# A change to a kernel

A Trainium2 kernel in raw Bass. Each change is traced through the code before it is run; then its result is given, and at the end why.

## The inputs

From the reference program:

~~~python
D_MODEL = 1024
BATCH = 1
SEQ = 256
DEPTH = 2
D_FF = 2816
GDN_HEADS = 8
GDN_DK = 128
GDN_DV = 128
GDN_CONV = 4
CHUNK = 64
CNV_CH = 1024
CNV_K = 31
W_Q = GDN_HEADS * GDN_DK
W_K = GDN_HEADS * GDN_DK
W_V = GDN_HEADS * GDN_DV
W_Z = GDN_HEADS * GDN_DV
W_BETA = GDN_HEADS
W_A = GDN_HEADS
W_GLU = 2 * CNV_CH
W_GATE = 2 * D_MODEL
SPLITS = [int(s) for s in np.cumsum([W_Q + W_K + W_V, W_Z, W_BETA, W_A, W_GLU])]
P_IN = W_Q + W_K + W_V + W_Z + W_BETA + W_A + W_GLU + W_GATE
RMS_EPS = 1e-6
LN_EPS = 1e-5
DEPTH_2 = 1
MLSTM_HEADS = 4
MLSTM_HEAD_DIM = 256
MLSTM_WIDTH = MLSTM_HEADS * MLSTM_HEAD_DIM
MLSTM_CHUNK = 128
N_GATE_COLS = 4 * MLSTM_HEADS
LRU_WIDTH = D_MODEL
LRU_BLOCKS = 8
LRU_BLOCK_DIM = LRU_WIDTH // LRU_BLOCKS
LRU_C = 8.0
CONV_WIDTH = 4
CONV_PAD = (2, 1)
PEER_HEADS = 8
PEER_N_KEYS = 128
PEER_N_EXPERTS = PEER_N_KEYS * PEER_N_KEYS
PEER_QUERY_DIM = 256
PEER_HALF = PEER_QUERY_DIM // 2
PEER_TOPK = 16
PEER_TOKEN_BLOCK = 128
EPS = 1e-6
def setup_inputs(seed=0):
    out = dict(first_inputs(seed))
    for name, value in second_inputs(seed + 1).items():
        if name != "x":
            out[name + "_2"] = value
    return out
def setup_inputs(seed=0):
    import zlib
    import numpy as np
    out = dict(_drawn_inputs(seed))
    spreads = {}
    factors = {'ffn1_norm_post': 2.688,
     'gdn_norm_w': 2.934,
     'ffn2_norm_pre': 3.137,
     'ffn2_norm_post': 4.137,
     'norm1_g_2': 3.819,
     'mlstm_conv_b_2': 5.119,
     'mlstm_norm_g_2': 50.59,
     'lru_b_r_2': 22.921,
     'lru_b_i_2': 8.0,
     'norm2_g_2': 22.379,
     'final_norm_g_2': 7.942}
    for name, (base, spread) in spreads.items():
        noise = np.random.default_rng([zlib.crc32(name.encode()), seed]).standard_normal(out[name].shape)
        drawn = base * np.exp(spread * noise) if base else spread * noise
        out[name] = __import__('jax').numpy.asarray(drawn.astype(out[name].dtype))
    for name, factor in factors.items():
        out[name] = (out[name] * factor).astype(out[name].dtype)
    return out
~~~

## The kernel

This version passes the check below. Parts that the changes do not touch are left out, as marked.

~~~python
from itertools import islice
import numpy as np
import concourse.bass as bass
from concourse import mybir
F32 = mybir.dt.float32
F32R = mybir.dt.float32r
I32 = mybir.dt.int32
U32 = mybir.dt.uint32
ALU = mybir.AluOpType
ACT = mybir.ActivationFunctionType
AX = mybir.AxisListType
P = 128
NT = 256
KT = 8
LAYERS = 2
D_FF = 2816
FF = D_FF // 256
RMS_EPS, LN_EPS = 1e-6, 1e-5
# ... lines 19 to 25 stand in the diff
        self.sem, self.unit, self.n, self.value, self.counted = nc.alloc_semaphore(name), unit, 0, {}, False
    def by(self, ins, *key):
        self.n += self.unit
        assert self.value.get(key, None if self.counted else self.n) == self.n, key
        self.value[key] = self.n
        ins.then_inc(self.sem, self.unit)
    def at(self, *key):
        return self.sem, self.value[key] if self.counted else 0
class Waits:
    def __init__(self, eng):
        self.eng, self.passed = eng, {}
    def wait_ge(self, sem, value):
        if self.passed.get(sem.num, 0) < value:
            self.eng.wait_ge(sem, value)
            self.passed[sem.num] = value
class Unemitted:
    def __getattr__(self, name):
        return self.nothing
    def nothing(self, *args, **kw):
        return self
class Signals:
    def __init__(self, nc):
        self.all = []
        def s(name, unit=1):
            self.all.append(Signal(nc, name, unit))
            return self.all[-1]
        self.loaded = [s(f"weights_loaded{i}", 16) for i in range(SLOTS)]
        self.high, self.low = s("weights_high"), s("weights_low")
        self.rest = s("weights_rest_by_pool")
        self.used = s("weights_used")
        self.x_high, self.x_low = s("operand_high"), s("operand_low")
        self.out_act, self.out_dve = s("block_out_by_act"), s("block_out_by_dve")
        self.params, self.x_in, self.lru_w_in, self.stored = (
            s(n, 16) for n in ("params_in", "x_in", "lru_weights_in", "last_rows"))
        self.const_pool, self.const_dve = s("constants_by_pool"), s("constants_by_dve")
        self.turned, self.turned_out, self.columns = s("turned"), s("turned_out"), s("param_columns")
        self.squared, self.gathered, self.summed, self.std, self.inverse = (
            s(n) for n in ("norm_squared", "norm_gathered", "norm_summed", "norm_root", "norm_inverse"))
        self.squares_added, self.diagonal, self.row, self.gained = s("norm_squares_added"), s("norm_diagonal"), s("norm_row"), s("norm_branch_gained")
        self.scaled, self.added_pool, self.added_dve = s("norm_scaled"), s("residual_by_pool"), s("residual_by_dve")
        self.gate_scaled, self.silu_scaled = s("ffn_gate_scaled"), s("ffn_silu_scaled")
        self.silu, self.product, self.product_high, self.product_low, self.y_bank = (
            s(n) for n in ("ffn_silu", "ffn_product", "ffn_product_high", "ffn_product_low", "y_bank_full"))
        self.heads_pe, self.heads_act, self.heads_dve = s("head_logits"), s("head_beta"), s("head_decay")
        self.heads_pool = s("head_weights_apart")
        self.glu_act, self.glu_dve, self.tap = s("glu_gate"), s("glu_product"), s("conv_tap")
        self.ln_pe, self.ln_act, self.ln_dve = s("layernorm_sums"), s("layernorm_act"), s("layernorm_dve")
        self.gate, self.qkv_silu, self.centred = s("gate_sigmoid"), s("qkv_silu"), s("conv_centre_tap")
        self.delta_pe, self.delta_act, self.delta_dve = s("delta_products"), s("delta_copies"), s("delta_steps")
        self.branch, self.branch_pool = s("branch_added"), s("lru_branch_gated")
        self.gates_pe, self.gates_act, self.gates_dve = s("mlstm_logits"), s("mlstm_exp"), s("mlstm_decay")
        self.lru_pe, self.lru_act, self.lru_dve = s("lru_products"), s("lru_act"), s("lru_steps")
        self.mlstm_pe, self.mlstm_act, self.mlstm_dve = s("mlstm_products"), s("mlstm_act"), s("mlstm_steps")
        self.score_pe, self.score_act, self.score_dve = s("score_products"), s("scores_out"), s("scores_ready")
        self.choose, self.exp, self.counting = s("choose_step"), s("softmax_exp"), s("counting_made")
        self.u_in = [s(f"u_row_in{i}", 16) for i in range(U_ROWS)]
        self.v_in = [s(f"v_row_in{i}", 16) for i in range(V_ROWS)]
        self.dotted, self.gelu, self.weighed, self.diag, self.summed_v, self.taken = (
            s(n) for n in ("u_dotted", "expert_gelu", "expert_weighed", "diagonals", "expert_sum", "expert_sum_added"))
        self.added_v = s("v_row_weighed_and_added")
        self.last_act, self.last_dve = s("last_norm_act"), s("last_norm_dve")
class Engines:
    def __init__(self, nc, emit):
        none = Unemitted()
        self.tensor, self.scalar, self.vector, self.gpsimd, self.sync = (
            (nc.tensor, nc.scalar, nc.vector, nc.gpsimd, nc.sync) if emit else (none,) * 5)
        self.pe, self.act, self.dve, self.pool, self.sp = (
            Waits(e) for e in (self.tensor, self.scalar, self.vector, self.gpsimd, self.sync))
        self.free = [[] for _ in range(8)]
    def bank_free(self, b):
        for sem, value in self.free[b]:
            self.pe.wait_ge(sem, value)
FFN_ORDER = [("gate", 0), ("up", 0), ("gate", 1), ("out", 0), ("up", 1)]
for _j in range(2, FF - 1):
    FFN_ORDER += [("gate", _j), ("out", _j - 1), ("up", _j)]
FFN_ORDER += [("gate", FF - 1), ("up", FF - 1), ("out", FF - 2), ("out", FF - 1)]
class Ring:
    def __init__(self):
        self.first, self.n = {}, 0
        for l in range(LAYERS):
            self.stage(("ffn1", l), len(FFN_ORDER))
            for name, n in (("glu", 8), ("qkv", 12), ("z", 4), ("gates", 8), ("cnv_o", 4), ("gdn_o", 4), ("mix_o", 4)):
                self.stage((name, l), n)
            self.stage(("ffn2", l), len(FFN_ORDER))
        for name, n in (("xl", 4), ("lru_gate", 4), ("xm", 8), ("merge", 8), ("mlstm", 3), ("branch_l", 4), ("branch_m", 4),
                        ("w_out", 4), ("sub_keys", 1), ("peer_q", 8)):
            self.stage((name, 2), n)
    def stage(self, key, n):
        self.first[key] = self.n
        self.n += n
RING = Ring()
def columns(w, layer, col):
    return w[layer:layer + 1, :, col:col + 256].rearrange("o (k p) c -> p (o k) c", p=P)
def wide(t):
    return t[:, :, :].rearrange("p (k q) c -> p k (q c)", k=2)
def flat(t):
    return t.rearrange("p a n -> p (a n)")
def pairs_of(i):
    return slice(2 * i, 2 * i + 2)
def halves(t):
    return [t[:, :, q * P:(q + 1) * P] for q in range(2)]
class Pair:
    def __init__(self, hi, lo):
        self.hi, self.lo = hi, lo
class LayerParams:
    NORMS = ["ffn1_norm_pre", "ffn1_norm_post", "mix_norm_pre", "mix_norm_post", "ffn2_norm_pre", "ffn2_norm_post",
             "cnv_dw_b", "cnv_ln_g", "cnv_ln_b", "cnv_b_o"]
    def __init__(self, sb, l):
        self.cols = sb(f"param_cols{l}", [P, 97])
        self.gdn_w = sb(f"gdn_conv_cols{l}", [P, 4 * 24])
        self.dw_w = sb(f"cnv_dw_cols{l}", [P, 31 * KT])
        self.w_ab = sb(f"w_beta_a{l}", [P, KT, 16])
        self.head = sb(f"head_params{l}", [8, 4])
    def gain(self, i):
        return self.cols[:, 8 * i:8 * i + 8]
class Memory:
    GLU_A, GLU_G, QKV, Z, GATES, TILES = 0, 8, 16, 40, 48, 64
    XM, O, XL, LRU_GATE, MERGE, LRU_X, LRU_F = 0, 8, 16, 24, 32, 48, 56
# ... lines 144 to 150 stand in the diff
        self.raw = [sb(f"weights{s}", [P, KT, 256]) for s in range(SLOTS)]
        at = lambda name, tiles, address: nc.alloc_sbuf_tensor_at(name, [P, tiles, NT], F32R, offset=address)
        tile = NT * 4
        self.low = [at(f"weights_low{s}", KT, self.ring_at + s * KT * tile) for s in range(SLOTS)]
        self.ones, self.ident, self.upto, self.from_ = (sb(n, [P, P]) for n in ("ones", "ident", "mask_s_le_t", "mask_s_ge_t"))
        self.level = sb("level_masks", [P, 7, P])
        self.beyond = sb("mask_beyond", [P, P])
        self.onehot = sb("onehot_columns", [P, 16, 16])
        self.pick = sb("row_pickers", [16, 16, P])
        self.x = sb("residual", [P, KT, NT])
        branch_at = self.next_address()
        self.y = sb("branch", [P, KT, NT])
        self.stat_ = sb("stat", [P, NT])
        self.eps = sb("rms_eps", [P, 16])
        self.inverse = sb("inverse_columns", [P, 2])
        self.stat = self.stat_[:, :]
        proj_at = self.next_address()
        self.proj = sb("proj", [P, self.TILES, NT])
        self.high = [at(f"weights_high{s}", KT, proj_at + (8 + s * KT) * tile) for s in range(HIGHS)]
        self.conv_at = self.next_address()
        self.conv = sb("gdn_conv", [P, 24, NT])
        self.w_heads = self.conv[:, 20:24, :].rearrange("p a n -> p (a n)")[:, 0:KT * 100].rearrange("p (k c) -> p k c", k=KT)
        conv_at = self.conv_at
        self.late_high = [at(f"weights_late_high{i}", KT, conv_at + (16 - 8 * i) * tile) for i in range(2)]
        operand_at = self.next_address()
        self.operand, self.spare = (sb(n, [P, KT, NT]) for n in ("operand", "spare"))
        self.split_x = Pair(at("operand_hi", KT, operand_at), at("operand_lo", KT, operand_at + KT * tile))
        self.split_merged = Pair(at("merged_hi", KT, proj_at), at("merged_lo", KT, branch_at))
        self.silu = sb("ffn_silu", [P, 2, NT])
        gated_at = self.next_address()
        self.gated = sb("ffn_gated", [P, 2, NT])
        self.split_gated = [Pair(at("ffn_gated_hi", 2, gated_at), at("ffn_gated_lo", 2, proj_at + 40 * tile)),
                            Pair(at("ffn_last_gated_hi", 2, proj_at + 42 * tile), at("ffn_last_gated_lo", 2, proj_at + 44 * tile))]
        self.rows = sb("param_rows", [P, 4, P])
        self.layer = [LayerParams(sb, l) for l in range(LAYERS)]
        self.block_w, self.block_ab = self.layer[0].dw_w[:, 0:152], self.layer[0].w_ab
        self.softplus_tmp = sb("softplus_tmp", [P, 2, 16])
        self.hrow = sb("head_rows", [8, 6, NT])
        self.tok = sb("token_cols", [P, 2, 4, 8])
        self.k_norm = sb("k_norms", [P, 2, 3, 8])
        self.q2 = [sb(f"q_decayed{g}", [P, 4, P]) for g in range(2)]
        self.norm16 = sb("row_norms", [16, NT])
        eight = lambda t, a: t[:, a:a + 4, :].rearrange("p a (b n) -> p (a b) n", b=2)
        names = ["D", "A", "KB", "T", "TT", "QK", "VB", "KX"]
        homes = [[(self.proj, 16 + 4 * g), (self.y, 4 * g), (self.proj, 8 + 4 * g), (self.proj, 4 * g), (self.spare, 4 * g),
                  (self.operand, 4 * g), (self.proj, 24 + 4 * g), (self.proj, 32 + 4 * g)] for g in range(2)]
        self.delta = [{n: eight(*at) for n, at in zip(names, home)} for home in homes]
        self.bias = sb("gate_bias", [4, 4])
        self.grow = self.hrow[0:4, :, :]
        self.cum = self.q2[0][0:4, :, :].rearrange("p a n -> p (a n)").rearrange("p (d n) -> p d n", d=2)
        self.lru_w = [self.proj[:, t:t + 8, :].rearrange("p a n -> p (a n)").rearrange("p (j e) -> p j e", e=P)
                      for t in (self.MERGE, self.MERGE + 8)]
        self.c_cols = sb("c_by_token", [P, 2, 2, 4])
        self.lam = sb("lru_decay", [P, 2, 16])
    def sb(self, name, shape, dt=F32):
        return self.nc.alloc_sbuf_tensor(name, shape, dt)
    def next_address(self):
        return (self.nc.sbuf_base + 31) // 32 * 32
    def two(self, b):
        return self.bank[b][:, :].rearrange("p (a n) -> p a n", a=2)
    def four(self, b):
        return self.bank[b][:, :].rearrange("p (j n) -> p j n", j=4)
class PeerMemory:
    def __init__(self, m):
        G = GROUP
        rows = flat(m.proj[:, :, :]).rearrange("p (s d) -> p s d", s=2 * G)
        first = RING.first["peer_q", 2]
        late = [(flat(m.raw[(first + j) % SLOTS][:, 4 * i:4 * i + 4, :]), first + j) for j in range(2, HEADS) for i in range(2)]
        self.u = [(rows[:, s, :], None) for s in range(G)] + late[0:4]
        self.v = [(rows[:, G + s, :], None) for s in range(G)] + late[4:12]
        self.v += [(flat(m.operand[:, 0:4, :]), first + HEADS - 1)]
        self.gain = flat(m.operand[:, 4:8, :])
        self.keys = flat(m.y[:, :, :]).rearrange("p (j n) -> p j n", n=P)
        self.q = [m.silu, m.gated]
        self.h_tok = m.upper[:, :].rearrange("p (t d) -> p t d", t=2)
        self.scratch, self.x_tok = (flat(a[:, :, :]).rearrange("p (t d) -> p t d", t=2) for a in (m.spare, m.y))
        diag = flat(m.x[:, :, :]).rearrange("p (s n) -> p s n", n=P)
        self.diag = [diag[:, p * G:(p + 1) * G, :] for p in range(2)]
        self.scores = flat(m.conv[:, 0:16, :]).rearrange("p (j n) -> p j n", n=P)
        self.scores_of = lambda h: self.scores.rearrange("p (t j) n -> p t j n", t=2)[:, :, 2 * h:2 * h + 2, :]
# ... lines 231 to 233 left out
        tables, at = flat(m.conv[:, 20:22, :]), [0]
# ... lines 235 to 241 left out
        self.half, self.half_i, self.row = ([table(16, dt) for _ in range(2)] for dt in (F32, U32, F32))
        self.index, self.gate = ([table(16, dt) for _ in range(3)] for dt in (U32, F32))
        self.sum, self.inv = table(1), table(1)
        self.counting, self.counting_i = table(16), table(16, I32)
        self.dots, self.acts, self.weights = ([table(G) for _ in range(2)] for _ in range(3))
        self.ss = table(4)
def sync_load(X, m, S, b, src, dst=None):
# ... lines 249 to 263 left out
def scalar_round(X, m, S, b, high, read_by=None):
# ... lines 265 to 294 left out
def scalar_out_round(X, m, S, l, i, halves_=(0, 1)):
# ... lines 296 to 300 left out
def vector_out_rest(X, m, S, l, i, halves_=(0, 1)):
# ... lines 302 to 318 left out
def tensor_three(X, out, w_hi, w_lo, x_hi, x_lo, start, stop, skip=False):
# ... lines 320 to 323 left out
def tensor_split_block(X, m, S, b, high, low, x, ready=(), bank=None):
    bank = b % BANKS if bank is None else bank
# ... lines 326 to 335 left out
def tensor_mix_blocks(X, m, S, l, name, n, taken, ready=()):
    first = RING.first[name, l]
# ... lines 338 to 342 left out
def tensor_blocks(X, m, S, stage, n, x, out, ready=()):
    first = RING.first[stage]
# ... lines 345 to 352 left out
    first = RING.first[stage]
# ... lines 354 to 375 left out
    S.const_pool.by(g.affine_select(out=m.pick[:, :, :], in_=m.pick[:, :, :], compare_op=ALU.is_equal, fill=0.0,
                                    base=0, pattern=[[-1, 16], [0, P]], channel_multiplier=1), "masks")
    g.iota(xor, pattern=[[1, P]], base=0, channel_multiplier=0)
    S.const_pool.by(g.iota(srow, pattern=[[0, P]], base=0, channel_multiplier=1), "iota")
# ... lines 380 to 398 left out
def tensor_input(X, m, S):
# ... lines 400 to 402 left out
    for k in range(KT):
        b = k % 4
        X.bank_free(b)
        for half in range(2):
            ins = t.transpose(m.bank[b][:, half * P:(half + 1) * P], x_rows(m)[:, half, k * P:(k + 1) * P], m.ident[:, :])
        S.turned.by(ins, "x", k)
        X.free[b] = [S.turned_out.at("x", k)]
# ... lines 410 to 413 left out
def sync_layer_params(X, m, S, io, l):
# ... lines 415 to 422 left out
    for i, name in enumerate(L.NORMS):
        load(m.rows[8 * i:8 * i + 8, 0, :], one(io[name]))
    load(m.rows[80:96, 0, :], one(io["cnv_pw1_b"]))
    load(m.rows[96:97, 0, :], one(io["gdn_norm_w"]))
    load(m.rows[0:96, 1, :], taps(io["gdn_conv_w"][l:l + 1, :, :]))
    load(m.rows[0:128, 2, :], taps(io["cnv_dw_w"][l:l + 1, 0:16, :]))
    load(m.rows[0:120, 3, :], taps(io["cnv_dw_w"][l:l + 1, 16:31, :]))
    load(L.head[:, 0:1], io["gdn_a_log"][l:l + 1, :].rearrange("o h -> h o"))
    S.params.by(sp.dma_start(L.head[:, 1:2], io["gdn_dt_bias"][l:l + 1, :].rearrange("o h -> h o")), l, "last")
def sync_block_params(X, m, S, io):
    sp = X.sync
    rows = lambda a: a[0:1].rearrange("o (k c) -> (o k) c", c=P) if len(a.shape) == 2 else a[0:1].rearrange("o t (k c) -> (o t k) c", c=P)
# ... lines 435 to 437 left out
    for i, group in enumerate((("norm1_g_2", "mlstm_conv_w_2", "mlstm_conv_b_2", "mlstm_norm_g_2", "lru_conv_w_2",
                                "lru_conv_b_2", "norm2_g_2"), ("lru_b_r_2", "lru_b_i_2", "lru_lambda_2"))):
        at = 0
        for name in group:
            r = rows(io[name])
            load(m.rows[at:at + r.shape[0], i, :], r)
# ... lines 444 to 447 left out
    S.params.by(sp.dma_start(m.bias[:, 3:4], io["b_gates_2"][0:1, 12:16].rearrange("o h -> h o")), 2, "last")
def param_rows(m, l):
    if l < LAYERS:
        L = m.layer[l]
        return [(97, L.cols[:, :]), (96, L.gdn_w[:, :]), (128, L.dw_w[:, 0:128]), (120, L.dw_w[:, 128:248])]
    return [(104, m.block_w[:, 0:104]), (48, m.block_w[:, 104:152])]
def tensor_params(X, m, S, l):
    t = X.tensor
    X.pe.wait_ge(*S.params.at(l, "last"))
    every = param_rows(m, l)
    for i, (n, cols) in enumerate(every):
        X.bank_free(4 + i)
        ins = t.transpose(m.bank[4 + i][:, 0:n], m.rows[0:n, i, :], m.ident[0:n, 0:n])
# ... lines 461 to 466 left out
        ins = v.tensor_copy(cols, m.bank[4 + i][:, 0:n])
# ... lines 468 to 481 left out
def tensor_square_columns(X, m, tiles, bank, first, last):
    for c in range(2):
        for k in range(2):
            ins = X.tensor.matmul(m.bank[bank][:, c:c + 1], tiles[:, k, c * P:(c + 1) * P], m.ones[:, 0:1],
                                  start=first and c == 0 and k == 0, stop=last and k == 1, skip_group_check=True)
# ... lines 487 to 491 left out
    ins = tensor_square_columns(X, m, m.operand[:, pairs_of(i), :], bank, i == 0, i == 3)
    if i == 3:
        S.summed.by(ins, n)
def tensor_spread_inverse(X, m, S, n, bank):
    for c in range(2):
        X.pe.wait_ge(*S.diagonal.at(n, c))
        ins = X.tensor.matmul(m.bank[bank][:, NT + c * P:NT + (c + 1) * P], m.ones[:, :], m.stat[:, c * P:(c + 1) * P],
                              start=True, stop=True)
    S.row.by(ins, n)
    X.free[bank] = [S.scaled.at(n, 3)]
# ... lines 502 to 504 left out
def vector_column_root(X, m, S, n):
# ... lines 506 to 510 left out
    X.dve.wait_ge(*S.row.at(n))
# ... lines 512 to 520 left out
def vector_scale_two(X, m, S, n, i, src, gain, out, row):
    for q, k in enumerate((2 * i, 2 * i + 1)):
        ins = X.vector.scalar_tensor_tensor(out=out[:, k, :], in0=src(i)[:, q, :], scalar=gain[:, k:k + 1], in1=row,
# ... lines 524 to 531 left out
        ins = X.scalar.activation(m.y[:, k, :], y_tiles(m)(i)[:, q, :], ACT.Copy, scale=gain[:, k:k + 1])
# ... lines 533 to 550 left out
        ins = X.tensor.matmul(m.bank[3][:, 0:NT], m.ones[:, :], m.y[:, q, :], start=(q == 0), stop=(q == 1))
    S.summed.by(ins, n)
    X.free[3] = [S.std.at(n)]
# ... lines 554 to 643 left out
def sync_ffn(X, m, S, stage, l, w_in, w_out, blocks=range(len(FFN_ORDER))):
# ... lines 645 to 656 left out
def tensor_ffn(X, m, S, stage, ready):
    w, first = X.pe, RING.first[stage]
    for i, (what, j) in enumerate(FFN_ORDER):
# ... lines 660 to 673 left out
        last = j == FF - 1
        for c, k in [(c, k) for c in range(KT) for k in range(2)] if last else [(c, k) for k in range(2) for c in range(KT)]:
            at = slice(c * P, (c + 1) * P)
            ins = tensor_three(X, m.bank[4 + c // 2][:, c % 2 * NT:(c % 2 + 1) * NT], hi[:, k, at], lo[:, k, at], x.hi[:, k, :],
                               x.lo[:, k, :], j == 0 and k == 0 and c % 2 == 0, last and k == 1, skip=True)
            if last and k == 1 and c in (1, 3, 5):
                S.y_bank.by(ins, stage, c // 2)
        S.used.by(ins, b)
def scalar_ffn(X, m, S, stage):
    a, w, first = X.scalar, X.act, RING.first[stage]
    for i, (what, j) in enumerate(FFN_ORDER):
# ... lines 685 to 690 left out
        elif what == "up":
            w.wait_ge(*S.product.at(stage, j))
            if 0 < j < FF - 1:
                w.wait_ge(*S.used.at(first + FFN_ORDER.index(("out", j - 1))))
            S.product_high.by(a.copy(gated_of(m, j).hi[:, :, :], m.silu[:, :, :]), stage, j)
def vector_ffn(X, m, S, stage):
    v, w, first = X.vector, X.dve, RING.first[stage]
# ... lines 698 to 720 left out
    step.by(v.scalar_tensor_tensor(out=a, in0=x, scalar=-1.0, in1=x, op0=ALU.mult, op1=ALU.max), n, "abs")
# ... lines 722 to 733 left out
        step.by(v.scalar_tensor_tensor(out=out, in0=out, scalar=2.0 / (2 * k + 1), in1=b, op0=ALU.add, op1=ALU.mult), n, k)
    w.wait_ge(*step.at(n, 1))
    step.by(v.scalar_tensor_tensor(out=out, in0=out, scalar=2.0, in1=a, op0=ALU.add, op1=ALU.mult), n, 0)
    w.wait_ge(*step.at(n, 0))
    step.by(v.scalar_tensor_tensor(out=out, in0=x, scalar=0.0, in1=out, op0=ALU.max, op1=ALU.add), n, "softplus")
def scalar_softplus(X, step, exp, n, a):
    X.act.wait_ge(*step.at(n, "abs"))
    exp.by(X.scalar.activation(a, a, ACT.Exp, scale=-1.0), n, "exp")
def vector_depthwise(X, S, n, src, dst, weight, taps, centre, tiles, bias=None, piece=None):
    v, w, done = X.vector, X.dve, 0
    order = [centre] + [k for k in range(taps) if k != centre]
    for at, k in enumerate(order):
        s = k - centre
        for c in tiles:
# ... lines 748 to 750 left out
            if k == centre:
                ins = v.tensor_scalar(dst(c), src(c), weight(k, c), None, ALU.mult) if bias is None else \
                    v.tensor_scalar(dst(c), src(c), weight(k, c), bias(c), ALU.mult, ALU.add)
            else:
                to, frm = (slice(-s, NT), slice(0, NT + s)) if s < 0 else (slice(0, NT - s), slice(s, NT))
                w.wait_ge(*S.tap.at(n, at - 1, c))
                ins = v.scalar_tensor_tensor(out=dst(c)[:, to], in0=src(c)[:, frm], scalar=weight(k, c),
                                             in1=dst(c)[:, to], op0=ALU.mult, op1=ALU.add)
            S.tap.by(ins, n, at, c)
def tensor_head_sums(X, m, signal, key, squares, n_rows, bank, per_row=1):
    n = n_rows * per_row
    for i in range(n):
        ins = X.tensor.matmul(m.bank[bank][0:n_rows, 0:NT], m.onehot[:, i // per_row, 0:n_rows], squares(i),
                              start=(i == 0), stop=(i == n - 1))
    signal.by(ins, *key)
def vector_head_sums(X, m, signal, key, summed, out, bank, eps, scale=1.0):
# ... lines 767 to 770 left out
def spread_row(X, m, bank, half, rows, n_rows, j):
    return X.tensor.matmul(m.bank[bank][:, half * NT:(half + 1) * NT], m.pick[0:n_rows, j, :], rows, start=True, stop=True)
# ... lines 773 to 782 left out
        S.glu_dve.by(v.scalar_tensor_tensor(out=proj[:, m.GLU_G + k, :], in0=proj[:, m.GLU_A + k, :], scalar=L.cols[:, 80 + k:81 + k],
                                            in1=proj[:, m.GLU_G + k, :], op0=ALU.add, op1=ALU.mult), l, k)
def vector_conformer_taps(X, m, S, l):
    v, w, L, last = X.vector, X.dve, m.layer[l], 30
    w.wait_ge(*S.glu_dve.at(l, KT - 1))
    w.wait_ge(*S.heads_act.at(l, "beta"))
    weight = lambda k, c: L.dw_w[:, 8 * k + c:8 * k + c + 1]
    glu = lambda c: m.proj[:, m.GLU_G + c, :]
    acc = lambda c: m.bank[4 + c // 2][:, c % 2 * NT:(c % 2 + 1) * NT]
    for at, k in enumerate(range(last - 1, -1, -1)):
        s = last - k
        for c in range(KT):
            bias = L.cols[:, 48 + c:49 + c]
            if at == 0:
                v.tensor_copy(acc(c)[:, 0:1], bias)
                ins = v.tensor_scalar(acc(c)[:, s:NT], glu(c)[:, 0:NT - s], weight(k, c), bias, ALU.mult, ALU.add)
            else:
                w.wait_ge(*S.tap.at(("cnv", l), at - 1, c))
                ins = v.scalar_tensor_tensor(out=acc(c)[:, s:NT], in0=glu(c)[:, 0:NT - s], scalar=weight(k, c), in1=acc(c)[:, s:NT],
# ... lines 802 to 804 left out
    for c in range(KT):
        w.wait_ge(*S.tap.at(("cnv", l), last - 1, c))
        S.tap.by(v.scalar_tensor_tensor(out=m.proj[:, m.GLU_A + c, :], in0=glu(c), scalar=weight(last, c), in1=acc(c),
                                        op0=ALU.mult, op1=ALU.add), ("cnv", l), last, c)
# ... lines 809 to 818 left out
        X.free[3] = [S.ln_act.at(l, "mean") if name == "mean" else S.ln_dve.at(l, "variance")]
# ... lines 820 to 859 left out
        ins = X.scalar.mul(m.conv[:, c, :], m.two(b % BANKS)[:, q, :], m.layer[l].gdn_w[:, 72 + c:73 + c])
# ... lines 861 to 874 left out
def pool_head_weights(X, m, S, l):
# ... lines 876 to 880 left out
    w.wait_ge(*S.params.at(l, "last"))
    src, n = (m.layer[l].w_ab, 8) if l < LAYERS else (m.block_ab, 4)
    for i in range(16 // n):
        ins = g.tensor_copy(m.w_heads[:, :, 32 * i:32 * i + n], src[:, :, n * i:n * i + n])
# ... lines 885 to 892 left out
        ins = t.matmul(m.bank[4][0:40, 0:NT], m.w_heads[:, k, 0:40], m.y[:, k, :], start=(k == 0), stop=(k == KT - 1))
    S.heads_pe.by(ins, l, "logits")
    X.free[4] = [S.heads_act.at(l, "beta"), S.heads_dve.at(l, "a_logit")]
def scalar_head_scalars(X, m, S, l):
# ... lines 897 to 899 left out
    w.wait_ge(*S.params.at(l, "last"))
# ... lines 901 to 916 left out
        at = slice(c * P, (c + 1) * P)
# ... lines 918 to 926 left out
    X.free[5] = [S.heads_dve.at(l, "tokens")]
# ... lines 928 to 940 left out
        self.W, self.S, self.V = ([B["T"][:, 0:4, :] for B in m.delta], [B["T"][:, 4:8, :] for B in m.delta],
                                  [B["A"] for B in m.delta])
# ... lines 943 to 950 left out
        ins = X.tensor.matmul(out[:, j, :], lhsT(j), rhs(j), start=True, stop=True)
# ... lines 952 to 956 left out
        ins = X.tensor.transpose(m.four(b)[:, j, :], m.conv[:, 8 * i + 4 * g + j, c * P:(c + 1) * P], m.ident[:, :])
    S.delta_pe.by(ins, l, "by_token", g, c, i)
    X.free[b] = [S.delta_act.at(l, "by_token", g, c, i)]
# ... lines 960 to 966 left out
        ins = X.scalar.activation(dst[:, 4 * c + j, :], m.four(b)[:, j, :], ACT.Copy, scale=f)
    S.delta_act.by(ins, l, "by_token", g, c, i)
def tensor_head_rows(X, m, S, l, g, b0, row, what, taken):
    for i in range(4):
        if i % 2 == 0:
            X.bank_free(b0 + i // 2)
        ins = spread_row(X, m, b0 + i // 2, i % 2, m.hrow[:, row, :], 8, 4 * g + i)
    S.delta_pe.by(ins, l, what, g)
    X.free[b0] = X.free[b0 + 1] = taken
# ... lines 976 to 980 left out
    X.free[b] = [S.delta_dve.at(l, "A", g, c)]
# ... lines 982 to 991 left out
        ins = X.tensor.transpose(m.bank[3][0:8, NT + c * P:NT + (c + 1) * P], m.k_norm[:, c, 1, :], m.ident[:, :])
    S.delta_pe.by(ins, l, "rk_rows")
    X.free[3] = [S.delta_dve.at(l, "b_rows")]
# ... lines 995 to 1042 left out
def vector_diff(X, m, S, l, g):
    v, tok, D = X.vector, m.tok, m.delta[g]["D"]
    X.dve.wait_ge(*S.delta_pe.at(l, "G_rows", g))
    for i in range(4):
        h = 4 * g + i
        G = m.bank[4 + i // 2][:, (i % 2) * NT:(i % 2 + 1) * NT]
# ... lines 1049 to 1051 left out
        ins = v.tensor_tensor(tok[:, 0, 2, h:h + 1], G[:, P - 1:P], m.k_norm[:, 0, 2, h:h + 1], ALU.subtract)
# ... lines 1053 to 1057 left out
        ins = X.vector.tensor_tensor(B["KB"].rearrange("p (h c) n -> p h (c n)", c=2)[:, pairs_of(i), :],
                                     m.conv[:, 8 + 4 * g + 2 * i:8 + 4 * g + 2 * i + 2, :], m.two(6 + i), ALU.mult)
# ... lines 1060 to 1081 left out
    V.by(v.scalar_tensor_tensor(out=m.k_norm[:, :, 2, :], in0=m.k_norm[:, :, 0, :], scalar=0.5, in1=m.tok[:, :, 1, :], op0=ALU.mult,
                                op1=ALU.add), l, "G_k")
# ... lines 1084 to 1111 left out
def tensor_delta(X, m, S, l):
# ... lines 1113 to 1121 left out
        X.free[b] = [V.at(l, "T", 0, g, c)]
# ... lines 1123 to 1127 left out
        X.free[b] = [V.at(l, "QK", g, c)]
# ... lines 1129 to 1198 left out
    X.free[6] = [V.at(l, "o_norms", "mean")]
    tensor_keep_going(X, m, 12)
    w.wait_ge(*A.at(l, "o_root"))
    for i in range(4):
        X.bank_free(4 + i)
        for half in range(2):
            ins = spread_row(X, m, 4 + i, half, m.norm16[0:8, :], 8, 2 * i + half)
# ... lines 1206 to 1247 left out
    V.by(v.scalar_tensor_tensor(out=m.norm16[0:8, :], in0=m.bank[6][0:8, 0:NT], scalar=1.0 / P, in1=m.hrow[:, 5, :], op0=ALU.mult,
                                op1=ALU.add), l, "o_norms", "mean")
# ... lines 1250 to 1311 left out
def tensor_mixer(X, m, S, l):
# ... lines 1313 to 1333 left out
    X.free[3] = [S.delta_dve.at(l, "q_sums")]
    early = tensor_delta_inputs(X, m, S, l)
    for _ in tensor_blocks(X, m, S, ("cnv_o", l), 4, m.proj[:, m.GLU_A:m.GLU_A + 8, :], S.out_dve, [S.ln_act.at(l, "silu", i) for i in range(4)]):
        next(early)
# ... lines 1338 to 1386 left out
def vector_mixer(X, m, S, l):
# ... lines 1388 to 1398 left out
    norm, early = vector_layernorm(X, m, S, l), vector_delta_inputs(X, m, S, l)
    next(norm)
    next(early)
    next(norm)
    next(early)
    w.wait_ge(*S.gate.at(l, 0))
    for b in range(4):
# ... lines 1406 to 1412 left out
        next(early)
# ... lines 1414 to 1440 left out
def vector_mlstm_gates(X, m, S):
    v, w, R, cum, V = X.vector, X.dve, m.grow, m.cum, S.gates_dve
    w.wait_ge(*S.params.at(2, "last"))
# ... lines 1444 to 1591 left out
def tensor_mlstm_weigh(X, m, S, h, d):
# ... lines 1593 to 1606 left out
    S.mlstm_pe.by(t.matmul(m.bank[2 + d][:, NT:2 * NT], m.pick[0:4, h, :], m.grow[:, 2 + d, :], start=True, stop=True), "rows", h, d)
# ... lines 1608 to 1728 left out
def vector_mlstm_weigh(X, m, S, h, d):
    v, w, V, sb = X.vector, X.dve, S.mlstm_dve, h % 2
    e, span = mlstm_e(m, h, d), SPANS[d]
    w.wait_ge(*S.mlstm_pe.at("rows", h, d))
# ... lines 1733 to 1738 left out
    for t in range(2):
        diag = slice(t * P, (t + 1) * P)
        ins = v.tensor_tensor(e[:, t, diag], e[:, t, diag], (m.upto if d == 0 else m.from_)[:, :], ALU.mult)
# ... lines 1742 to 1852 left out
HEAD_TURNS = [(t, h) for t in range(2) for h in range(HEADS)]
QUARTERS = [(t, half) for t in range(2) for half in range(2)]
# ... lines 1855 to 1863 left out
def tensor_sub_keys(X, m, S, turns):
    b = RING.first["sub_keys", 2]
    X.pe.wait_ge(*S.loaded[b % SLOTS].at(b))
    for i in turns:
# ... lines 1868 to 1871 left out
        X.free[4 + i] = [S.score_act.at("keys", i)]
def scalar_sub_keys(X, m, S, K):
    for i in range(4):
        X.act.wait_ge(*(S.used.at(RING.first["sub_keys", 2]) if i == 3 else S.score_pe.at("keys", i)))
        S.score_act.by(X.scalar.copy(K.keys[:, 4 * i:4 * i + 4, :], m.four(4 + i)), "keys", i)
def tensor_turn_quarter(X, m, S, name, src, n, b):
    half, q = QUARTERS[n]
    X.bank_free(b)
    for k in range(4):
        ins = X.tensor.transpose(m.bank[b][:, k * P:(k + 1) * P], src[:, 4 * q + k, half * P:(half + 1) * P], m.ident[:, :])
    S.score_pe.by(ins, name, n)
    X.free[b] = [S.score_act.at(name, n)] if name == "x" else []
def scalar_turn_quarter(X, m, S, name, rows, n, b):
    half, q = QUARTERS[n]
    X.act.wait_ge(*S.score_pe.at(name, n))
    S.score_act.by(X.scalar.copy(rows[:, half, q * 512:q * 512 + 512], m.bank[b][:, :]), name, n)
def tensor_head_scores(X, m, S, K, h):
# ... lines 1889 to 1891 left out
    X.pe.wait_ge(*S.score_act.at("keys", 3))
    for half in range(2):
        for s in range(2):
            ins = X.tensor.matmul(m.four(b)[:, 2 * half + s, :], K.q[h % 2][:, s, half * P:(half + 1) * P], K.keys[:, 2 * h + s, :],
                                  start=True, stop=True)
    S.score_pe.by(ins, "scores", h)
    X.free[b] = [S.score_act.at("scores", h)]
def scalar_head_scores(X, m, S, K, h):
    X.act.wait_ge(*S.score_pe.at("scores", h))
    S.score_act.by(X.scalar.copy(K.scores_of(h), m.bank[3][:, :].rearrange("p (t j n) -> p t j n", t=2, j=2)), "scores", h)
# ... lines 1902 to 1911 left out
def scalar_scores(X, m, S, K):
    first = RING.first["peer_q", 2]
    for h in range(HEADS):
        if h >= 2:
            X.act.wait_ge(*S.score_pe.at("scores", h - 2))
        scalar_take_block(X, m, S, first + h, K.q[h % 2][:, :, :])
        if h != 1:
            scalar_head_scores(X, m, S, K, max(h - 1, 0))
        if h == 2:
            scalar_choose(X, m, S, K, 0)
        if h == 3:
            scalar_gelu(X, m, S, K, 0)
        if h == 4:
            scalar_choose(X, m, S, K, 1)
        if h == 6:
            scalar_gelu(X, m, S, K, 1)
    scalar_head_scores(X, m, S, K, HEADS - 1)
    for n in range(4):
        scalar_turn_quarter(X, m, S, "x", K.x_tok, n, n)
def pool_counting(X, m, S, K):
    X.pool.wait_ge(*S.used.at(RING.first["w_out", 2]))
    S.counting.by(X.gpsimd.iota(K.counting_i, pattern=[[1, 16]], base=0, channel_multiplier=0), "made")
def vector_counting(X, m, S, K):
    X.dve.wait_ge(*S.counting.at("made"))
    S.score_dve.by(X.vector.tensor_copy(K.counting, K.counting_i), "counting")
    X.dve.wait_ge(*S.score_dve.at("counting"))
def vector_best16(X, step, lists, top, top_i):
    v, last = X.vector, len(lists) - 1
    for at in (0, 8):
        for j, x in enumerate(lists):
            ins = v.max(top[j][:, at:at + 8], x)
        yield from step(ins)
        for j, x in enumerate(lists):
            ins = v.max_index(top_i[j][:, at:at + 8], top[j][:, at:at + 8], x)
        yield from step(ins)
        if at == 0:
            for j, x in enumerate(lists):
                ins = v.match_replace(x, top[j][:, 0:8], x, LOWEST)
            yield from step(ins)
def vector_choose(X, m, S, K, n):
    v, w, p = X.vector, X.dve, n % 3
    half, h = HEAD_TURNS[n]
    taken = [0]
    def step(ins):
        i = taken[0]
        taken[0] += 1
        S.choose.by(ins, n, i)
        yield
        w.wait_ge(*S.choose.at(n, i))
    w.wait_ge(*S.score_act.at("scores", h))
    yield from step(v.tensor_copy(K.lists, K.scores[:, 2 * n:2 * n + 2, :]))
    yield from vector_best16(X, step, [K.lists[:, s, :] for s in range(2)], [K.top[:, s, :] for s in range(2)],
                             [K.top_i[:, s, :] for s in range(2)])
    rows = lambda a: a.unsqueeze(2).to_broadcast([P, 16, 16])
    cols = lambda a: a.unsqueeze(1).to_broadcast([P, 16, 16])
    v.tensor_copy(K.top_f, K.top_i)
    yield from step(v.tensor_tensor(K.pairs.rearrange("p (a b) -> p a b", a=16), rows(K.top[:, 0, :]), cols(K.top[:, 1, :]), ALU.add))
    yield from vector_best16(X, step, [K.pairs], [K.best], [K.pos])
    v.tensor_scalar(K.half_i[0], K.pos, 4, None, ALU.logical_shift_right)
    yield from step(v.tensor_scalar(K.half_i[1], K.pos, 15, None, ALU.bitwise_and))
    v.tensor_copy(K.half[0], K.half_i[0])
    yield from step(v.tensor_copy(K.half[1], K.half_i[1]))
    for i in range(2):
        yield from step(v.tensor_tensor(K.match, rows(K.half[i]), cols(K.counting), ALU.is_equal))
        yield from step(v.tensor_tensor(K.match, K.match, cols(K.top_f[:, i, :]), ALU.mult))
        yield from step(v.tensor_reduce(K.row[i], K.match, AX.X, ALU.add))
    yield from step(v.scalar_tensor_tensor(out=K.row[0], in0=K.row[0], scalar=float(KEYS), in1=K.row[1], op0=ALU.mult, op1=ALU.add))
    S.choose.by(v.tensor_copy(K.index[p], K.row[0]), n, "chosen")
    S.choose.by(v.tensor_scalar(K.gate[p], K.best, K.best[:, 0:1], None, ALU.subtract), n, "logits")
def vector_gate(X, m, S, K, n):
    v, w, p = X.vector, X.dve, n % 3
    w.wait_ge(*S.exp.at(n))
    S.choose.by(v.reciprocal(K.inv, K.sum), n, "over")
    w.wait_ge(*S.choose.at(n, "over"))
    S.choose.by(v.tensor_scalar(K.gate[p], K.gate[p], K.inv, None, ALU.mult), n, "gate")
def scalar_choose(X, m, S, K, n):
    p = n % 3
    X.act.wait_ge(*S.choose.at(n, "logits"))
    S.exp.by(X.scalar.activation(K.gate[p], K.gate[p], ACT.Exp, accum_out=K.sum), n)
def row_of(r):
# ... lines 1992 to 1999 stand in the diff
    for s in range(GROUP):
        r = i * GROUP + s
        home, block = homes[r % len(homes)]
        if r >= len(homes):
            X.pool.wait_ge(*done(S, *row_of(r - len(homes))))
        elif block is not None:
            X.pool.wait_ge(*S.used.at(block))
        at = bass.IndirectOffsetOnAxis(ap=K.index[n % 3][:, p * GROUP + s:p * GROUP + s + 1], axis=0)
        landed[r % len(homes)].by(X.gpsimd.indirect_dma_start(out=home, out_offset=None, in_=table, in_offset=at), r)
def vector_dot(X, m, S, K, i, s):
    n, p, r = i // 2, i % 2, i * GROUP + s
    u = K.u[r % len(K.u)][0]
    X.dve.wait_ge(*S.u_in[r % len(K.u)].at(r))
    if i >= 2:
        X.dve.wait_ge(*S.gelu.at(i - 2))
    S.dotted.by(X.vector.tensor_tensor_reduce(out=u, in0=u, in1=K.h_tok[:, n // HEADS, :], scale=1.0, scalar=0.0,
                                              op0=ALU.mult, op1=ALU.add, accum_out=K.dots[p][:, s:s + 1]), i, s)
def vector_weigh(X, m, S, K, i):
    n, p = divmod(i, 2)
# ... lines 2019 to 2047 stand in the diff
    if i >= 2:
        X.act.wait_ge(*S.weighed.at(i - 2))
    S.gelu.by(X.scalar.activation(K.acts[i % 2], K.dots[i % 2], ACT.Gelu), i)
def scalar_diagonals(X, m, S, K, i):
# ... lines 2052 to 2072 stand in the diff
def pool_experts(X, m, S, K, io):
    for i in range(GROUPS + 1):
        if i < GROUPS:
            pool_rows(X, m, S, K, i, K.u, S.u_in, u_row_done, io["peer_u_2"][0])
        if i:
            pool_rows(X, m, S, K, i - 1, K.v, S.v_in, v_row_done, io["peer_v_2"][0])
HALF_DONE = HALF + 2
CHOICES = len(HEAD_TURNS)
def vector_experts(X, m, S, K):
    for _ in vector_choose(X, m, S, K, 0):
        pass
    X.dve.wait_ge(*S.score_pe.at("h", 3))
    choice = vector_choose(X, m, S, K, 1)
    for i in range(GROUPS):
        if i % 2 and i // 2 + 2 < CHOICES:
            choice = vector_choose(X, m, S, K, i // 2 + 2)
        for s in range(GROUP):
            vector_dot(X, m, S, K, i, s)
            if s == 4 and i == 0:
                vector_gate(X, m, S, K, 0)
            if s == 4 and i % 2 and i // 2 + 1 < CHOICES:
# ... lines 2094 to 2114 stand in the diff
        if i >= 2:
            scalar_gelu(X, m, S, K, i)
        if i and i % 2 == 0 and i // 2 + 1 < CHOICES:
            scalar_choose(X, m, S, K, i // 2 + 1)
        if i == HALF_DONE:
            scalar_last_norm(X, m, S, K, 0)
        if i == GROUPS - 1:
            scalar_sqrt_table(X, m, 11)
        scalar_diagonals(X, m, S, K, i)
def tensor_experts(X, m, S, K):
    for i in range(GROUPS):
        tensor_group(X, m, S, K, i)
def scalar_last_norm(X, m, S, K, t):
    a, w = X.scalar, X.act
    w.wait_ge(*S.taken.at(t))
    S.last_act.by(a.activation(K.scratch[:, t, :], K.x_tok[:, t, :], ACT.Square, accum_out=K.ss[:, 2 * t:2 * t + 1]), t, "squares")
    r = K.ss[:, 2 * t + 1:2 * t + 2]
    w.wait_ge(*S.last_dve.at(t, "inverse"))
    S.last_act.by(a.activation(r, r, ACT.Sqrt), t, "root")
def vector_last_norm(X, m, S, K, t):
    v, w = X.vector, X.dve
    w.wait_ge(*S.x_in.at("gain"))
    r, x = K.ss[:, 2 * t + 1:2 * t + 2], K.x_tok[:, t, :]
    w.wait_ge(*S.last_act.at(t, "squares"))
    S.last_dve.by(v.tensor_scalar(r, K.ss[:, 2 * t:2 * t + 1], 1.0 / (KT * P), RMS_EPS, ALU.mult, ALU.add), t, "mean")
    w.wait_ge(*S.last_dve.at(t, "mean"))
    S.last_dve.by(v.reciprocal(r, r), t, "inverse")
    w.wait_ge(*S.last_act.at(t, "root"))
    S.last_dve.by(v.scalar_tensor_tensor(out=x, in0=x, scalar=r, in1=K.gain, op0=ALU.mult, op1=ALU.mult), t, "out")
def sync_store(X, m, S, K, io):
    for t in range(2):
        X.sp.wait_ge(*S.last_dve.at(t, "out"))
        S.stored.by(X.sync.dma_start(io["out"][0, t * P:(t + 1) * P, :], K.x_tok[:, t, :]), t)
    X.sp.wait_ge(*S.stored.at(1))
def sync_program(X, m, S, K, io):
    sync_input(X, m, S, io)
    sync_ffn(X, m, S, ("ffn1", 0), 0, io["ffn1_w_in"], io["ffn1_w_out"], range(AHEAD))
    sync_layer_params(X, m, S, io, 0)
    for l in range(LAYERS):
        sync_ffn(X, m, S, ("ffn1", l), l, io["ffn1_w_in"], io["ffn1_w_out"], range(0 if l else AHEAD, len(FFN_ORDER)))
        sync_mixer(X, m, S, io, l)
        if l + 1 < LAYERS:
            sync_layer_params(X, m, S, io, l + 1)
        else:
            sync_block_params(X, m, S, io)
        sync_ffn(X, m, S, ("ffn2", l), l, io["ffn2_w_in"], io["ffn2_w_out"])
    sync_block(X, m, S, io)
    sync_scores(X, m, S, K, io)
    sync_store(X, m, S, K, io)
def tensor_program(X, m, S, K):
    tensor_input(X, m, S)
    tensor_params(X, m, S, 0)
    for l in range(LAYERS):
        tensor_keep_going(X, m, 6 if l else 8)
        tensor_ffn(X, m, S, ("ffn1", l), split_at(S, ("pre1", l)))
        tensor_post_norm(X, m, S, ("post1", l), 10)
        tensor_pre_norm(X, m, S, ("mix", l))
        tensor_mixer(X, m, S, l)
        tensor_post_norm(X, m, S, ("post", l), 22)
        tensor_params(X, m, S, l + 1)
        tensor_keep_going(X, m, 6)
        tensor_ffn(X, m, S, ("ffn2", l), split_at(S, ("pre2", l)))
        tensor_post_norm(X, m, S, ("post2", l), 22 if l + 1 < LAYERS else 10)
    tensor_pre_norm(X, m, S, "norm1")
    tensor_block_two(X, m, S)
    tensor_pair_columns(X, m, S, "norm2", 2, 3)
    tensor_sub_keys(X, m, S, (0, 1))
    tensor_pair_columns(X, m, S, "norm2", 3, 3)
    tensor_sub_keys(X, m, S, (2, 3))
    tensor_spread_inverse(X, m, S, "norm2", 3)
    tensor_keep_going(X, m, 6)
    tensor_scores(X, m, S, K)
    tensor_experts(X, m, S, K)
def x_ready_at(S, l):
    return added_at(S, ("post2", l - 1)) if l else [S.turned_out.at("x", 2 * i + 1) for i in range(4)]
def scalar_program(X, m, S, K):
    scalar_input(X, m, S)
    X.act.wait_ge(*S.const_pool.at("eps"))
    scalar_sqrt_table(X, m, 0)
    for l in range(LAYERS):
# ... lines 2195 to 2296 left out
~~~

## The check

Each version is built for the chip and then run in the instruction-level simulator with its race detector on. The run must end, and the outputs must be finite and agree with the reference within bounds. A version can fail by a data race, a semaphore race, a deadlock, NaN or inf, wrong values, a read of memory that it has not written, or a refusal by the build. The simulator fills memory that was never written with NaN and refuses most reads of bytes that still belong to an earlier tile.

## Change 1, to the kernel above

~~~diff
--- before.py
+++ after.py
@@ -19,7 +19,7 @@
 LOWEST = -3.0e38
 SLOTS, BANKS, HIGHS, AHEAD = 6, 3, 4, 2
 GROUP, U_ROWS, V_ROWS = 8, 12, 17
-PE_ROWS, DVE_ROWS = (0, 2, 4, 6), (1, 3, 5, 7)
+DVE_ALONE = 0
 HEADS, TOP, KEYS = 8, 16, 128
 class Signal:
     def __init__(self, nc, name, unit=1):
@@ -144,7 +144,10 @@
     def __init__(self, nc):
         self.nc = nc
         sb = self.sb
-        self.bank = [nc.alloc_psum_tensor(f"bank{b}", [P, 512], F32) for b in range(4)]
+        self.bank = [nc.alloc_psum_tensor(f"bank{b}", [P, 512], F32) for b in range(2)]
+        self.two_banks_ = nc.alloc_psum_tensor("banks_2_and_3", [P, 1024], F32)
+        self.two_banks = self.two_banks_[:, :]
+        self.bank += [self.two_banks_[:, 512 * b:512 * b + 512] for b in range(2)]
         self.upper = nc.alloc_psum_tensor("banks_4_to_7", [P, 2048], F32)
         self.bank += [self.upper[:, 512 * b:512 * b + 512] for b in range(4)]
         self.ring_at = self.next_address()
@@ -1992,8 +1995,12 @@
     return divmod(r, GROUP)
 def u_row_done(S, i, s):
     return S.dotted.at(i, s)
+def pe_rows(i):
+    return () if i < DVE_ALONE else (0, 2, 4, 6)
+def dve_rows(i):
+    return [s for s in range(GROUP) if s not in pe_rows(i)]
 def v_row_done(S, i, s):
-    return S.summed_v.at(i, s) if s in PE_ROWS else S.added_v.at(i, s)
+    return S.summed_v.at(i, s) if s in pe_rows(i) else S.added_v.at(i, s)
 def pool_rows(X, m, S, K, i, homes, landed, done, table):
     n, p = divmod(i, 2)
     X.pool.wait_ge(*S.choose.at(n, "chosen"))
@@ -2019,29 +2026,39 @@
     X.dve.wait_ge(*S.gelu.at(i))
     X.dve.wait_ge(*S.choose.at(n, "gate"))
     if i >= 2:
-        X.dve.wait_ge(*S.diag.at(i - 2, PE_ROWS[-1]))
-        X.dve.wait_ge(*S.added_v.at(i - 2, DVE_ROWS[-1]))
+        if pe_rows(i - 2):
+            X.dve.wait_ge(*S.diag.at(i - 2, pe_rows(i - 2)[-1]))
+        X.dve.wait_ge(*S.added_v.at(i - 2, dve_rows(i - 2)[-1]))
     S.weighed.by(X.vector.tensor_tensor(K.weights[p], K.acts[p], K.gate[n % 3][:, p * GROUP:(p + 1) * GROUP], ALU.mult), i)
+def pe_sum(m, t):
+    return [m.bank[4 * t + half] for half in range(2)]
+def dve_sum(m):
+    return m.two_banks
 def vector_add_row(X, m, S, K, i, s):
-    v, w, r, sum_ = X.vector, X.dve, i * GROUP + s, K.scratch[:, i // HALF, :]
+    v, w, r, sum_ = X.vector, X.dve, i * GROUP + s, dve_sum(m)
     row, weight = K.v[r % len(K.v)][0], K.weights[i % 2][:, s:s + 1]
     w.wait_ge(*S.weighed.at(i))
     w.wait_ge(*S.v_in[r % len(K.v)].at(r))
-    if i % HALF == 0 and s == DVE_ROWS[0]:
+    if i % HALF == 0 and s == dve_rows(i)[0]:
+        if i:
+            w.wait_ge(*S.added_v.at("x", 0))
         S.added_v.by(v.tensor_scalar(sum_, row, weight, None, ALU.mult), i, s)
         return
-    w.wait_ge(*(S.added_v.at(i - 1, DVE_ROWS[-1]) if s == DVE_ROWS[0] else S.added_v.at(i, DVE_ROWS[DVE_ROWS.index(s) - 1])))
+    rows = dve_rows(i)
+    w.wait_ge(*(S.added_v.at(i - 1, dve_rows(i - 1)[-1]) if s == rows[0] else S.added_v.at(i, rows[rows.index(s) - 1])))
     S.added_v.by(v.scalar_tensor_tensor(out=sum_, in0=row, scalar=weight, in1=sum_, op0=ALU.mult, op1=ALU.add), i, s)
+def vector_take_own_sum(X, m, S, K, t):
+    x = K.x_tok[:, t, :]
+    X.dve.wait_ge(*S.score_act.at("x", 3))
+    X.dve.wait_ge(*S.added_v.at(HALF * (t + 1) - 1, dve_rows(HALF)[-1]))
+    S.added_v.by(X.vector.tensor_tensor(x, x, dve_sum(m), ALU.add), "x", t)
 def vector_add_experts(X, m, S, K, t):
-    x, sum_ = K.x_tok[:, t, :], K.scratch[:, t, :]
-    X.dve.wait_ge(*S.score_act.at("x", 3))
-    X.dve.wait_ge(*S.added_v.at(HALF * (t + 1) - 1, DVE_ROWS[-1]))
-    S.added_v.by(X.vector.tensor_tensor(x, x, sum_, ALU.add), "x", t)
+    x = K.x_tok[:, t, :]
     X.dve.wait_ge(*S.added_v.at("x", t))
-    X.dve.wait_ge(*S.summed_v.at(HALF * (t + 1) - 1, PE_ROWS[-1]))
+    X.dve.wait_ge(*S.summed_v.at(HALF * (t + 1) - 1, pe_rows(HALF)[-1]))
     for half in range(2):
         at = slice(half * 512, half * 512 + 512)
-        ins = X.vector.tensor_tensor(x[:, at], x[:, at], m.bank[2 * t + half][:, :], ALU.add)
+        ins = X.vector.tensor_tensor(x[:, at], x[:, at], pe_sum(m, t)[half][:, :], ALU.add)
     S.taken.by(ins, t)
 def scalar_gelu(X, m, S, K, i):
     X.act.wait_ge(*S.dotted.at(i, GROUP - 1))
@@ -2052,21 +2069,26 @@
     p = i % 2
     X.act.wait_ge(*S.weighed.at(i))
     if i >= 2:
-        X.act.wait_ge(*S.summed_v.at(i - 2, PE_ROWS[-1]))
-    for s in PE_ROWS:
+        for s in pe_rows(i - 2)[-1:]:
+            X.act.wait_ge(*S.summed_v.at(i - 2, s))
+    for s in pe_rows(i):
         S.diag.by(X.scalar.activation(K.diag[p][:, s, :], m.ident[:, :], ACT.Copy, scale=K.weights[p][:, s:s + 1]), i, s)
 def tensor_group(X, m, S, K, i):
     t, w, p, half = X.tensor, X.pe, i % 2, i // HALF
-    if i % HALF == 0:
-        X.bank_free(2 * half)
-        X.bank_free(2 * half + 1)
-    for s in PE_ROWS:
+    first, last = max(HALF * half, DVE_ALONE), HALF * half + HALF - 1
+    if i == first:
+        if half:
+            w.wait_ge(*S.dotted.at(HALF - 1, GROUP - 1))
+        else:
+            X.bank_free(0)
+            X.bank_free(1)
+    for s in pe_rows(i):
         r = i * GROUP + s
         w.wait_ge(*S.diag.at(i, s))
         w.wait_ge(*S.v_in[r % len(K.v)].at(r))
         for c in range(2):
-            ins = t.matmul(m.bank[2 * half + c][:, :], K.diag[p][:, s, :], K.v[r % len(K.v)][0][:, c * 512:c * 512 + 512],
-                           start=(i % HALF == 0 and s == PE_ROWS[0]), stop=(i % HALF == HALF - 1 and s == PE_ROWS[-1]))
+            ins = t.matmul(pe_sum(m, half)[c][:, :], K.diag[p][:, s, :], K.v[r % len(K.v)][0][:, c * 512:c * 512 + 512],
+                           start=(i == first and s == 0), stop=(i == last and s == pe_rows(i)[-1]))
         S.summed_v.by(ins, i, s)
 HALF = len(HEAD_TURNS)
 GROUPS = 2 * len(HEAD_TURNS)
@@ -2094,21 +2116,24 @@
                 vector_gate(X, m, S, K, i // 2 + 1)
             for _ in islice(choice, 1 if i else 3):
                 pass
-        for s in DVE_ROWS:
+        for s in dve_rows(i - 1):
             if i:
                 vector_add_row(X, m, S, K, i - 1, s)
-            if s == DVE_ROWS[0]:
+            if s == dve_rows(i - 1)[0]:
                 vector_weigh(X, m, S, K, i)
             for _ in islice(choice, 2):
                 pass
         if i % 2 == 0:
             for _ in choice:
                 pass
+        if i == HALF:
+            vector_take_own_sum(X, m, S, K, 0)
         if i == HALF_DONE:
             vector_add_experts(X, m, S, K, 0)
             vector_last_norm(X, m, S, K, 0)
-    for s in DVE_ROWS:
+    for s in dve_rows(GROUPS - 1):
         vector_add_row(X, m, S, K, GROUPS - 1, s)
+    vector_take_own_sum(X, m, S, K, 1)
     vector_add_experts(X, m, S, K, 1)
 def scalar_experts(X, m, S, K):
     for i in range(GROUPS):
~~~

### Trace

1. The diff, in order.
- Constants: `PE_ROWS`, `DVE_ROWS` go and `DVE_ALONE = 0` comes.
- `Memory`: banks 0 and 1 stay separate tensors, and banks 2 and 3 become `two_banks_`, [P, 1024] F32, with two 512-column views appended to `bank`.
- `pe_rows(i)`, `dve_rows(i)`, `v_row_done`: the row split becomes a function of i.
- `vector_weigh`: the wait on `diag` is conditional on `pe_rows(i - 2)`.
- `pe_sum(m, t)` is banks 4t and 4t+1. `dve_sum(m)` is banks 2 and 3.
- `vector_add_row`: the sum moves from `K.scratch` (SBUF, `spare`) to `dve_sum`, with a wait on `added_v` ("x", 0) for the second half.
- `vector_take_own_sum` is split out of `vector_add_experts`, which now reads `pe_sum`.
- `scalar_diagonals`, `tensor_group`: functional rows. The second half waits on `dotted` (15, 7) instead of bank 2 and 3 frees.
- `vector_experts`: loops over `dve_rows(i - 1)`, takes the own sum at i == 16 and again at the end.

2. Row functions. `HALF` = 16, `GROUPS` = 32. For i ≥ 0, `pe_rows(i)` is (0, 2, 4, 6) and `dve_rows(i)` is [1, 3, 5, 7]. For i = -1, `-1 < 0` gives () and [0..7]. In `vector_experts` at i = 0 the loop therefore makes 8 trips, with no add row, `vector_weigh(0)` at s = 0, and `islice(choice, 2)` eight times. The choice is drained at i = 0 anyway by `if i % 2 == 0`. No index is missed.

3. Allocation. 2 banks + 1024 F32 (4 KiB, two banks) + 2048 F32 (four banks) fill the 8 banks. `bank[2]` and `bank[3]` are views like those of `upper`, and users index them with `[:, :]` or slices. Each matmul still writes at most 512 F32 in one bank. The space closes exactly.

4. Operands. `tensor_scalar(sum_, row, weight)` writes fp32 PSUM from an SBUF row. `scalar_tensor_tensor(out=sum_, in0=row, ..., in1=sum_)` has one tensor input in PSUM, and `tensor_tensor(x, x, dve_sum(m))` likewise. The Trainium skill's PSUM page allows VectorE 4-byte writes and at most one PSUM tensor input, so these operands are legal.

5. PE sum, second half, in banks 4 and 5. `h_tok` is `upper` as two token halves: t = 0 in banks 4 and 5, t = 1 in banks 6 and 7. `vector_dot` for i = 0..15 reads t = 0. At i = 16 the PE executes `w.wait_ge(*S.dotted.at(HALF - 1, GROUP - 1))`, so the last read of banks 4 and 5 is over. Dots for i ≥ 16 read other banks. `start` holds for i == first and s == 0 in both banks, once each, and `stop` at i = 15 or 31, s = 6. This region holds.

6. PE sum, first half, in banks 0 and 1: `X.bank_free(0)` and `X.bank_free(1)` wait for the ACT copies of the turned x quarters. Banks 0 and 1 are read later by `vector_add_experts` at i = 18, after `summed_v` (15, 6). Holds.

7. DVE sum in banks 2 and 3: who used them before? `scalar_head_scores` reads `m.bank[3][:, :]` for every head, filled by the PE in `tensor_head_scores`. At the end of `scalar_scores`, `scalar_turn_quarter(X, m, S, "x", K.x_tok, n, n)` for n = 0..3 reads banks 0 to 3, filled by PE transposes. Question: does the DVE wait for these before its first write there?

8. The first write is `vector_add_row(0, 1)`, in trip i = 1. `i % HALF == 0 and s == 1` holds, and `if i:` is false for i = 0. Its waits are `weighed` (0) and `v_in` for r = 1 only. The wait `S.score_act.at("x", 3)` stands in `vector_take_own_sum`, first reached at i = 16.

9. Could an earlier DVE wait imply it? Before that write the DVE has passed `score_pe` ("h", 3), the waits of choices 0 and 1, the start of choice 2 (`score_act` ("scores", 2)), `gelu` (0), the `u_in` rows 0 to 15, and at i = 1, s = 4, `vector_gate(1)` with `exp` (1). `exp` (1) is issued by ACT at h == 4, after `scalar_head_scores` 3. ACT's copies of scores 4 to 7 and the x quarters come later.

10. Could "h", 3 come late on the PE? `tensor_scores` is left out. But ACT at h == 3 runs `scalar_gelu(0)`, which needs `dotted` (0, 7), which the DVE issues only after ("h", 3). ACT takes the q blocks of heads 4 to 7 after that. So ("h", 3) must precede the PE scores of those heads, or nothing would proceed. It cannot order the final use of bank 3.

11. Could `v_in` for r = 1 imply it? The pool queue runs u rows of group 0, u rows of group 1, then v rows of group 0. In u group 1, r = 8..11 wait on `used` for first+2 and first+3, and r = 12..15 wait on `dotted` (0, 0..3). v row 1 has home block None. Nothing reaches the later scores or x.

12. The other direction: ACT at h == 6 executes `scalar_gelu(1)`, needing `dotted` (1, 7). Only afterwards come the take of block first+7, the copies of scores 6 and 7, and the x quarters. On the DVE, `dotted` (1, 7) is followed by a few choice steps and then `vector_add_row(0, 1)`. PE scores for head 7 need `K.q[1]`, copied by ACT after `gelu` (1). These PE writes and ACT reads of bank 3 therefore run beside the DVE write of banks 2 and 3, with no semaphore between. The x quarter transposes into banks 2 and 3 wait on bank-free lists that name ACT copies, and the printed free entries carry no `added_v`. The old home, `spare`, had no such users among these printed steps. The PSUM page says two engines on one bank and quadrant together raise a collision, and that no hardware arbitration helps.

13. Consequence beyond the overlap: a PE transpose of x landing after row 1 overwrites the running sum, and a DVE write landing before an ACT copy corrupts scores or x. Values would suffer, but the unordered pair is met first.

14. Half turnover: at i = 16, `vector_add_row(15, ...)` is finished, then `vector_take_own_sum(0)` waits `added_v` (15, 7). At i = 17, `vector_add_row(16, 1)` waits `added_v` ("x", 0) before overwriting. `vector_add_experts` waits the same key and then `summed_v`. The final order is own sum 1, then experts 1. Closed, and no cycle arises from the `dotted` (15, 7) wait, since the dots do not depend on PE group 16.

15. Weighing: the row split, second-half PE banks, operands and turnover hold. The fault is the missing order between the DVE's first writes to banks 2 and 3 and the remaining score and x traffic there. No printed wait, direct or transitive, closes it, and the dependency chain puts much of that traffic after the same `dotted` signal. The race detector should report this as a data race before values are compared.

Verdict before the run: it fails with a data race (chance of passing: 4 in 100).

### Result

The version failed with a data race.

~~~text
PsumBankConflict: PSUM bank conflict (core 0): DVE WRITE(banks_2_and_3) and the earlier PE WRITE(banks_2_and_3) both use PSUM bank 2, partitions 0-31, and nothing orders them: the earlier instruction is PE instruction #12607 and engine DVE is only synchronized with PE instructions through #12571.
Prior Instruction I-14411 :  PE Matmult out=[dt.float32@banks_2_and_3_set+256:[[1024, 128], [1, 256]]] in=[dt.float32@operand_set+1792:[[2048, 128], [1, 256]], dt.float32@weights2_set+1920:[[2048, 128], [1, 128]]] start_tensor_calc=False stop_tensor_calc=True tile_size=(128, 128) tile_position=(0, 0)  update:S[weights_used]++1
Current Instruction I-21067 : DVE TensorScalarPtr wait:S[v_row_in1]>=16 out=[dt.float32@banks_2_and_3_set:[[1024, 128], [1, 1024]]] in=[dt.float32@proj_set+9216:[[16384, 128], [1, 1024]], dt.float32@gdn_conv_set+5507:[[6144, 128], [1, 1]]] op0=AluOpType.mult reverse0=False op1=AluOpType.bypass reverse1=False apply_transpose=False is_tensor_scalar_addr=False is_scalar_tensor_tensor=False is_tensor_tensor_scan=False negate_second_output=False  update:S[v_row_weighed_and_added]++1
~~~

## Trying a fix

Steps 8 and 12 found it: `vector_add_row(0, 1)`, I-21067, waits only on `weighed` and `v_row_in1`, so DVE knows PE through #12571 only, and nothing orders its write after PE #12607, a block product signalling `weights_used`, which also writes bank 2. The first row has to wait for the last copy, `score_act` ("x", 3).

~~~diff
--- before.py
+++ after.py
@@ -2041,6 +2041,5 @@
     w.wait_ge(*S.v_in[r % len(K.v)].at(r))
     if i % HALF == 0 and s == dve_rows(i)[0]:
-        if i:
-            w.wait_ge(*S.added_v.at("x", 0))
+        w.wait_ge(*(S.added_v.at("x", 0) if i else S.score_act.at("x", 3)))
         S.added_v.by(v.tensor_scalar(sum_, row, weight, None, ALU.mult), i, s)
         return
~~~

ACT copies banks 2 and 3 last in the x quarters, after PE filled them, so the wait orders DVE behind both engines. The new risk is a deadlock. ACT needs `exp` (1) inputs and `dotted` (1, 7) on its way there, and DVE issues both before this row; it needs no `weighed` (1) until later. No cycle shows in printed lines. The left-out `tensor_scores` and dummy products of `tensor_keep_going` remain the doubt. Chance of passing: 87 in 100.

The patched version passed the check.

The run confirms that the wait closes the reported pair and that no deadlock follows; the patched version was not run on a chip. It cures the fault. What it gives up is overlap: behind row (0, 1) the DVE's `vector_weigh(1)` and the following steps of choice 2 now stand until the last x quarter is copied. The same wait at the head of `vector_take_own_sum` is now redundant.

## Why change 1 failed

The rule comes from the message ("nothing orders them") and the PSUM page of the Trainium skill: two engines on one bank and quadrant collide without arbitration. Before the change the DVE's sum lay in `K.scratch`, in SBUF, and the only expert sum in banks 2 and 3 was the PE's second-half sum, behind `X.bank_free`. On a chip (not run) an overlap would raise PSUM_COLLISION or lose data.

The trace in hindsight. The forecast was right. Steps 8 to 12 decided it: the `S.score_act.at("x", 3)` wait is first reached at i = 16, and no printed wait covers the later PE work. Step 7 answered "who used them before?" with scores and x quarters only; the projection blocks on bank `b % BANKS` also use bank 2, and the reported PE write is likely one of them, since the lines that place the peer_q blocks are left out. Step 12's "a few choice steps" is one: `islice(choice, 1 if i else 3)` gives one advance after the last dot at i = 1. The score bank on the PE side, in step 7, rests on left-out lines, with ACT's `m.bank[3]` printed. The result settles that bank 2 is unordered; the bank 3 and x-quarter overlaps are not separately shown, and the patched version's wait covers them too.

To carry over. When an accumulator moves from SBUF into PSUM banks that earlier stages share, list every user of each bank, including blocks placed by a modulo, and find the wait or waits before the accumulator's first write that together cover all of the earlier uses, on every engine.
